# A change to a kernel

A Trainium2 kernel in Tile. Each change is traced through the code before it is run; then its result is given, and at the end why.

## The inputs

From the reference program:

~~~python
D_MODEL = 1024
BATCH = 1
SEQ = 256
DEPTH = 1
CHUNK = 64
Q_BLOCK = 128
ATT_WIDTH = D_MODEL // 2
ATT_HEAD_DIM = 64
ATT_HEADS = ATT_WIDTH // (2 * ATT_HEAD_DIM)
LRU_WIDTH = D_MODEL - ATT_WIDTH
LRU_BLOCKS = 8
LRU_BLOCK_DIM = LRU_WIDTH // LRU_BLOCKS
LRU_C = 8.0
CONV_WIDTH = 4
IN_COLS = 3 * ATT_WIDTH + 2 * LRU_WIDTH
N_EXPERTS = 32
TOP_K = 4
D_EXPERT = D_MODEL
SWIGLU_LIMIT = 7.0
SWIGLU_ALPHA = 1.702
EXPERT_BLOCK = 256
ALPHA = (2.0 * DEPTH) ** 0.25
BETA = (8.0 * DEPTH) ** -0.25
LN_EPS = 1e-5
SUBLN_EPS = 1e-5
kernel_name = "hybrid_diffattn_rglru_moe_deepnorm"
~~~

The reference program's inputs, by name, type and shape:

~~~text
x: float32 [1, 256, 1024]
ln0_g: float32 [1024]
ln0_b: float32 [1024]
w_in: float32 [1, 1024, 2560]
conv_w: float32 [1, 4, 512]
conv_b: float32 [1, 512]
w_rg_a: float32 [1, 8, 64, 64]
b_rg_a: float32 [1, 8, 64]
w_rg_x: float32 [1, 8, 64, 64]
b_rg_x: float32 [1, 8, 64]
lru_lambda: float32 [1, 512]
lam_q1: float32 [1, 64]
lam_k1: float32 [1, 64]
lam_q2: float32 [1, 64]
lam_k2: float32 [1, 64]
subln_g: float32 [1, 128]
w_out: float32 [1, 1024, 1024]
ln1_g: float32 [1, 1024]
ln1_b: float32 [1, 1024]
w_router: float32 [1, 1024, 32]
b_router: float32 [1, 32]
w_gu: float32 [1, 32, 1024, 2048]
b_gu: float32 [1, 32, 2048]
w_down: float32 [1, 32, 1024, 1024]
b_down: float32 [1, 32, 1024]
ln2_g: float32 [1, 1024]
ln2_b: float32 [1, 1024]
~~~

## The kernel

This version passes the check below. Parts that the changes do not touch are left out, as marked.

~~~python
import math
from contextlib import ExitStack
import concourse.bass as bass
import concourse.tile as tile
from concourse import mybir
from concourse._compat import with_exitstack
from concourse.masks import make_identity
F32 = mybir.dt.float32
F32R = mybir.dt.float32r
I32 = mybir.dt.int32
AF = mybir.ActivationFunctionType
OP = mybir.AluOpType
AX = mybir.AxisListType
ENG = mybir.EngineType
P = 128
D = 1024
T = 256
NT = T // P
KT = D // P
H = 4
NE = 32
CAP = 64
NX = 15
ALPHA = 2.0 ** 0.25
EPS = 1e-5
LAM_INIT = 0.8 - 0.6 * math.exp(-0.0)
BIG = 1e30
BIGGEST = 3.4028234663852886e38
NW1 = 6
LATE = 13
NPRE = 4
SLOTS = (0, 0, 0, 0, 2, 1, 0, 4, 0, 5)
NH = 6
NU = 4
FIN = (10, 12)
WARM = 9
SB = 4
LOP = ((0, 2, 3), (1, 3), (1, 3), (0, 1, 3), (0, 1, 2, 3), (0, 2), (1,))
RING = 1024
TKW = dict(schedule_with_timeline_sim=True)
GROUPS = [[e, e + 1] for e in range(0, NE, 2)]
@with_exitstack
def trunk(ctx, tc, x, ln0_g, ln0_b, w_in, conv_w, conv_b, w_rg_a, b_rg_a, w_rg_x, b_rg_x,
# ... lines 44 to 46 left out
    ctx.enter_context(tc.manual_schedule(engines={ENG.PE, ENG.SP}))
    V, A, PE, G, SP = nc.vector, nc.scalar, nc.tensor, nc.gpsimd, nc.sync
    PSUM = bass.MemoryType.PSUM
    keep = ctx.enter_context(tc.tile_pool(name="keep", bufs=1))
    wpool = ctx.enter_context(tc.tile_pool(name="wpool", bufs=NW1, reuse_waits="tile"))
    sb, sa, sr = ExitStack(), ExitStack(), ExitStack()
    pb = sb.enter_context(tc.tile_pool(name="pb", bufs=1, side="right"))
    pr = sr.enter_context(tc.tile_pool(name="pr", bufs=1, side="right"))
    pa = sa.enter_context(tc.tile_pool(name="pa", bufs=1))
    s1p, s2p = ExitStack(), ExitStack()
    psp = s1p.enter_context(tc.tile_pool(name="psp", bufs=4, space=PSUM, side="right"))
    pss = s2p.enter_context(tc.tile_pool(name="pss", bufs=2, space=PSUM))
    wpool2 = []
    def f32(ap):
        return ap.bitcast(F32)
    def ps1(name):
        return psp.tile([P, 512], F32, tag="ps", name=name)
    def ps2(name):
        return pss.tile([P, 2, 512], F32, tag="sc", name=name)
    acc = [keep.tile([P, D], F32, name=f"acc{t}") for t in range(NT)]
    def kunit(t, name, shape=(P, D)):
        return keep.tile(list(shape), F32, tag=f"K{t}", name=name)
    def unit(tag, name, shape=(P, 4, T), dtype=F32):
        return pa.tile(list(shape), dtype, tag=tag, name=name)
    def wtile(name, pool=0):
        return (wpool, *wpool2)[pool].tile([P, 4096], F32, tag=f"w{pool}", name=name)
    def load_in(c, parts=1, between=()):
        src = w_in[0][:, c * 512:(c + 1) * 512].rearrange("(j p) n -> p j n", p=P)
        ws = []
# ... lines 76 to 85 left out
    def load_out(c):
        ws = []
        ww = wtile(f"wout{c}").rearrange("p (h j n) -> p h j n", h=2, j=2)
        for h in range(2):
            w = ww[:, h]
            o = c * 512 + h * 256
            SP.dma_start(w, w_out[0][o:o + 256, :].rearrange("(j p) n -> p j n", p=P))
            ws.append(w)
        return ws
    def in_pair(c, jp):
        return win[c][jp // 2][:, 2 * (jp % 2):2 * (jp % 2) + 2]
    tmps = [pa.tile([P, 2, T], F32, tag="s", bufs=SB, name=f"xn{k2}") for k2 in range(SB)]
# ... lines 98 to 104 left out
    distm = pa.tile([P, 384], F32, name="distm")
    lamt = pa.tile([1, 6, 64], F32, tag="s", bufs=SB, name="lamt")
    lamr, lam2 = lamt[:, 0:4], lamt[:, 4:6]
    rows_d = pa.tile([16, P], F32, tag="rows", name="rows_d")
    rows_c = pa.tile([32, P], F32, tag="rows", name="rows_c")
    rows_1 = keep.tile([16, P], F32, name="rows_1")
    row_s = pa.tile([1, P], F32, name="row_s")
# ... lines 112 to 122 left out
    for dst, src in ((rows_c[0:16, :], conv_w[0].rearrange("w (b c) -> (w b) c", c=P)),
                     (rows_c[16:20, :], conv_b.rearrange("o (b c) -> (o b) c", c=P)),
                     (rows_c[20:24, :], b_rg_a[0].rearrange("(b two) d -> b (two d)", two=2)),
                     (rows_c[24:28, :], b_rg_x[0].rearrange("(b two) d -> b (two d)", two=2)),
                     (rows_c[28:32, :], lru_lambda.rearrange("o (b c) -> (o b) c", c=P))):
# ... lines 128 to 139 left out
    wr = pb.tile([P, KT, NE], F32, name="wr")
    SP.dma_start(wr.rearrange("p (d j) e -> p d (j e)", j=2), w_router[0].rearrange("(d p j) e -> p d (j e)", p=P, j=2))
    br = pb.tile([1, NE], F32, name="br")
    SP.dma_start(br, b_router)
    bgu = pa.tile([P, 2, 512], F32, tag="atto", name="bgu")
    bgs = [keep.tile([P, 512], F32R, name=f"bgu{i}") for i in range(2)]
# ... lines 146 to 150 left out
    nchunk = [0]
    W = {}
    seq = [(e, h) for e in range(NE - 2) for h in range(NH)]
    seq += [(NE - 2 + i // NU, i % NU) for i in range(2 * NU)]
    seq += [(e, h) for e in (NE - 2, NE - 1) for h in range(NU, NH)]
    def load_chunk():
        i = nchunk[0]
        nchunk[0] += 1
        e, h = seq[i]
        w = wtile(f"we{e}_{h}", SLOTS[i % len(SLOTS)])
        if h < NU:
            SP.dma_start(w, w_gu[0, e].rearrange("(d p j) n -> p d (j n)", p=P, j=2)[:, h])
            for j in range(2):
                W[e, 2 * h + j] = w[:, j * 2 * D:(j + 1) * 2 * D]
            return
        for g in range(2):
            s = w_down[0, e].rearrange("(g b p j) n -> p g b (j n)", g=2, p=P, j=2)[:, g, h - NU]
            c = KT + 2 * (h - NU) + g
            W[e, c] = w[:, g * 2 * D:(g + 1) * 2 * D]
            for q in (slice(0, D), slice(D, 2 * D)) if (i, g) == (len(seq) - 1, 1) else (slice(0, 2 * D),):
                SP.dma_start(W[e, c][:, q], s[:, q])
    def w_dn(e, m, j, c0, n):
        return W[e, KT + m % 2 * 2 + m // 2][:, j * D + c0:j * D + c0 + n]
    for _ in range(NPRE):
        load_chunk()
    ident = keep.tile([P, P], F32, name="ident")
    make_identity(nc, ident)
    warm = keep.tile([P, 1], F32, name="warm")
    eps_t = keep.tile([P, 1], F32, name="eps_t")
    V.memset(eps_t, EPS)
    zero_t = keep.tile([P, 1], F32, name="zero_t")
    V.memset(zero_t, 0.0)
    A.activation(warm, eps_t, AF.Sqrt)
    ones = keep.tile([P, P], F32, name="ones")
# ... lines 185 to 189 left out
    before = pb.tile([P, P], F32, name="before")
    G.memset(before, 1.0)
    G.affine_select(out=before, in_=before, pattern=[[1, P]], compare_op=OP.is_gt, fill=0.0,
                    base=0, channel_multiplier=-1)
    iota2 = keep.tile([P, 2, CAP], F32, name="iota2")
    G.iota(iota2, pattern=[[0, 2], [1, CAP]], base=1, channel_multiplier=0,
           allow_small_or_imprecise_dtypes=True)
    sq = {}
    def ln_var(st, name, pool):
        mv = pool.tile([P, 2], F32, tag="mv", bufs=2, name=f"mv_{name}")
        V.bn_aggr(mv, st)
        rs = pool.tile([P, 1], F32, tag="rs", bufs=2, name=f"rs_{name}")
        sq[name] = A.activation(rs, mv[:, 1:2], AF.Sqrt, bias=eps_t, scale=1.0)
        return mv, rs
    def ln_finish(st, name, pool):
        mv, rs = ln_var(st, name, pool)
        V.reciprocal(rs, rs)
        return mv, rs
    def split(hi, src, lo, eng=None, act=True):
        if act:
            A.activation(hi, src, AF.Copy)
        else:
            V.tensor_copy(hi, src)
        return (eng or V).tensor_sub(lo, src, f32(hi))
    def bcast_row(ps, rows, j, start=True, stop=True):
        PE.matmul(ps, ident[:16, j:j + 1].to_broadcast([16, P]), rows, start=start, stop=stop, skip_group_check=True)
    def pairs(ap):
        return ap.rearrange("p (d q j) -> p d j q", q=P, j=2)
    def small_transpose(dst, src, ps, rows):
        PE.matmul(ps[:, :rows], src, ident[:rows, :rows], start=True, stop=True)
        V.tensor_copy(dst, ps[:, :rows])
    def pieces(name):
        return [pr.tile([P, 1024], F32R, tag=tag, bufs=n, name=f"{tag}{name}") for tag, n in (("hi", 4), ("lo", 3))]
    halves = {}
    def f32hi(c, jp):
        halves[c, jp] = [t.rearrange("p (j n) -> p j n", j=2) for t in pieces(f"{c}_{jp}")]
        return halves[c, jp][0]
    def split_lo(c, jp):
        hi, lo = halves[c, jp]
        (G if jp in LOP[c] else V).tensor_sub(lo, in_pair(c, jp), f32(hi))
    def split_in(c):
        last = None
        for jp in range(4):
            hi, lo = [t.rearrange("p (j n) -> p j n", j=2) for t in pieces(f"{c}_{jp}")]
            i = split(hi, in_pair(c, jp), lo, G if jp in LOP[c] else V)
            halves[c, jp] = hi, lo
            if jp not in LOP[c]:
                last = i
        return last
    def split_out(c):
        for j in range(4):
            if (c, j) == (1, 3):
                hi = pr.tile([P, 1024], F32R, tag="hi", bufs=4, name="hio1_3")
                lo = keep.tile([P, D], F32R, tag="K1", name="loo1_3")
            else:
                hi, lo = pieces(f"o{c}_{j}")
            split(hi, wout[c][j // 2][:, j % 2], lo, G if j in LOP[5 + c] else V)
            halves[5 + c, j] = hi, lo
    lps = [ps2(f"lnb{i}") for i in range(2)]
    wps = [lps[1][:, i] for i in range(2)]
    def busy(n, ps=None):
        for i in range(n):
            PE.matmul(wps[0][:, :P] if ps is None else ps, ident, ident, start=True, stop=True)
    busy(WARM)
    gb = pa.tile([P, 2, KT], F32, name="gb")
    hold = pr.tile([P, 1024], F32R, tag="hi", bufs=4, name="hold")
    V.memset(f32(hold[:, 0:1]), 0.0)
    xh = pr.tile([P, KT, T], F32R, tag="xh", name="xh")
    pst = [psp.tile([P, 2, T], F32, tag="ps", name=f"xT{k2}") for k2 in range(4)]
    st0 = [pa.tile([P, 2, 6], F32, tag="st", bufs=2, name=f"st0_{t}") for t in range(NT)]
    def stats(t, h):
        V.bn_stats(st0[t][:, h], xt[t][:, h * 512:(h + 1) * 512])
    def rows_n(t, mv, rs):
        V.tensor_scalar(xt[t], xt[t], mv[:, 0:1], rs, op0=OP.subtract, op1=OP.mult)
        for k in range(KT):
            PE.transpose(pst[k // 2][:, k % 2, t * P:(t + 1) * P], xt[t][:, k * P:(k + 1) * P], ident)
    def lnb_rows(i, ks):
        for k in ks:
            bcast_row(lps[i][:, k // 4, k % 4 * P:(k % 4 + 1) * P], rows_d, i * KT + k, k % 4 == 0)
    def scaled(k2):
        tmp = tmps[k2]
# ... lines 271 to 281 left out
    def rest(k2):
        sl = slice(2 * k2, 2 * k2 + 2)
        return V.tensor_sub(xo[:, sl], tmps[k2], f32(xh[:, sl]))
    with tc.manual_schedule(engines={ENG.DVE, ENG.Activation}):
# ... lines 286 to 316 left out
    def passes(c, jp, j, k, m):
        hi, lo = halves[c, jp]
        ms = slice(m * P, (m + 1) * P)
        return (hi[:, j, ms], xh[:, k]), (hi[:, j, ms], xo[:, k]), (lo[:, j, ms], xh[:, k])
    def proj(c, ps, ks, ms=(0, 1, 2, 3)):
        for k in ks:
            for m in ms:
                for i, (a, b) in enumerate(passes(c, k // 2, k % 2, k, m)):
                    PE.matmul(ps[m // 2][:, m % 2], a, b, start=k == 0 and m % 2 == 0 and i == 0,
                              stop=k == KT - 1 and i == 2, skip_group_check=True)
    def pj(c):
        return [psp.tile([P, 2, T], F32, tag="ps", name=f"pj{c}_{h}") for h in range(2)]
# ... lines 329 to 331 left out
    ps = pj(0)
# ... lines 333 to 336 left out
    ps = pj(1)
# ... lines 338 to 346 left out
    lams = pa.tile([1, 2], F32, name="lams")
    lam1 = pa.tile([1, 1], F32, name="lam1")
    lam = pa.tile([P, 1], F32, name="lam")
    with tc.issue_after(ln_xo.ins):
        V.tensor_mul(lam2, lamr[:, 0::2, :], lamr[:, 1::2, :])
    V.tensor_reduce(lams, lam2, axis=AX.X, op=OP.add)
    A.activation(lams, lams, AF.Exp)
    V.tensor_sub(lam1, lams[:, 0:1], lams[:, 1:2])
    V.tensor_scalar(lam1, lam1, LAM_INIT, None, op0=OP.add)
    ps = ps2("ps_lam")[:, 0]
# ... lines 357 to 363 left out
    def scores(h):
# ... lines 365 to 370 left out
        s = pa.tile([P, 2, 384], F32, tag="s", bufs=SB, name=f"s{h}")
# ... lines 372 to 374 left out
        mx = pa.tile([P, 2, 2], F32, tag="mx", bufs=2, name=f"mx{h}")
        zs = pa.tile([P, 2, 2], F32, tag="zs", bufs=2, name=f"zs{h}")
# ... lines 377 to 395 left out
    pc = pa.tile([P, 8, 4], F32, name="pc")
# ... lines 397 to 409 left out
    csp = pa.tile([P, 4], F32, name="csp")
    e1 = pa.tile([P, 4], F32, name="e1")
    s1 = pa.tile([P, 4], F32, name="s1")
    z1 = pa.tile([P, 4], F32, name="z1")
    h1 = pa.tile([P, 4], F32, name="h1")
    ncsp = pa.tile([P, 4], F32, name="ncsp")
    V.scalar_tensor_tensor(e1, pc[:, 7], -1.0, pc[:, 7], op0=OP.mult, op1=OP.max)
    A.activation(e1, e1, AF.Exp, scale=-1.0)
    G.tensor_scalar(s1, e1, 2.0, None, op0=OP.add)
# ... lines 419 to 426 left out
    G.tensor_scalar(h1, h1, 2.0, None, op0=OP.mult)
    G.tensor_scalar(csp, pc[:, 7], -1.0, 0.0, op0=OP.mult, op1=OP.max)
    G.tensor_add(csp, csp, h1)
    G.tensor_scalar(ncsp, csp, 8.0, None, op0=OP.mult)
# ... lines 431 to 433 left out
    def values(ks):
        for k in ks:
            hi, lo = halves[2, k // 2]
            for t in range(NT):
                ts = slice(t * P, (t + 1) * P)
                for i, (a, b) in enumerate(((xh[:, k, ts], hi[:, k % 2]), (xo[:, k, ts], hi[:, k % 2]),
                                            (xh[:, k, ts], lo[:, k % 2]))):
                    PE.matmul(vps[t], a, b, start=k == 0 and i == 0, stop=k == KT - 1 and i == 2)
    def weights_t(h):
        ps = ps1(f"aT{h}")
        for i in range(3):
            PE.transpose(ps[:, i * P:(i + 1) * P], sm[h][:, 0, i * P:(i + 1) * P], ident)
        A.activation(sm[h][:, 1], ps[:, :384], AF.Copy)
# ... lines 447 to 455 left out
    for which, dst, bi in ((0, r_t, 5), (1, i_t, 6)):
        for h in range(2):
            ps = psp.tile([P, 2, T], F32, tag="ps", name=f"gate{which}_{h}")
# ... lines 459 to 477 left out
    V.scalar_tensor_tensor(th, a2, 1.0, th, op0=OP.add, op1=OP.mult)
# ... lines 479 to 482 left out
    two = keep.tile([P, 64], F32, name="two")
# ... lines 484 to 486 left out
    gsub = pa.tile([P, 1], F32, name="gsub")
    gb1 = keep.tile([P, 2, KT], F32, name="gb1")
    ps = ps1("gb1_ps")
    small_transpose(gsub, row_s, ps, 1)
    V.tensor_scalar(gsub, gsub, 1.0 - LAM_INIT, None, op0=OP.mult)
    ps = ps1("gb1_ps")
# ... lines 493 to 497 left out
    on = unit("U2", "on", (P, NT, H, P))
    ms = pa.tile([P, NT, H], F32, name="ms")
# ... lines 500 to 517 left out
    wrg = pb.tile([P, KT, NE], F32, name="wrg")
    wrb = pb.tile([P, KT, NE], F32, name="wrb")
    wsum = pb.tile([P, 2, NE], F32, name="wsum")
    cwb = pb.tile([P, 2, NE], F32, name="cwb")
# ... lines 522 to 525 left out
    atth = pa.tile([P, 4, T], F32R, tag="atth", name="atth")
    atto = pa.tile([P, 4, T], F32R, tag="atto", name="atto")
# ... lines 528 to 553 left out
    ps = ps2("cw_ps")[:, 0]
# ... lines 555 to 557 left out
    mix = [[ps1(f"mix{t}_{n}") for n in range(2)] for t in range(NT)]
    def out_mm(t, n, h, o, hl, first, last):
        ts, ns = slice(t * P, (t + 1) * P), slice(n * 512, (n + 1) * 512)
        for i, (a, b) in enumerate(((h[:, ts], hl[0][:, ns]), (o[:, ts], hl[0][:, ns]), (h[:, ts], hl[1][:, ns]))):
            PE.matmul(mix[t][n], a, b, start=first and i == 0, stop=last and i == 2)
# ... lines 563 to 566 left out
    def out_rec(t, n, js=range(4)):
        for j in js:
            out_mm(t, n, rech[:, j], reco[:, j], halves[6, j], False, j == 3)
    pgu, begun, picks = [], {}, {}
    sgu, smc = ExitStack(), ExitStack()
    def open_pgu():
        pgu.append(sgu.enter_context(tc.tile_pool(name="pgu", bufs=3, space=PSUM, reuse_waits="tile")))
    def begin_gu(e, bs=range(2), pk=None):
        ps = begun.setdefault(e, {})
        if not ps:
            picks[e] = keep.tile([P, 2, CAP], F32R, tag="pick", bufs=2, name=f"pick{e}")
            src = pk[:, :, None] if pk is not None else two.rearrange("p (g c) -> p g c", g=2)[:, :, e:e + 1]
            A.activation(picks[e], src.to_broadcast([P, 2, CAP]), AF.Copy)
        for b in bs:
            ps[b] = pgu[-1].tile([P, 512], F32, tag="gu", name=f"h{e}_{b}")
            PE.matmul(ps[b], picks[e].rearrange("p g w -> p (g w)"), bgs[b], start=True, stop=False,
                      skip_group_check=True)
    def hint(label, cond):
        tc.mark_branch_hint_location(label, cond, [ENG.PE])
    n1 = [kunit(t, f"n1_{t}") for t in range(NT)]
    rT = pr.tile([P, KT, T], F32, tag="xh", name="rT")
    sel = keep.tile([P, NT, NE], F32, name="sel")
    gate = keep.tile([P, NT, NE], F32, name="gate")
    posm = keep.tile([P, NT, NE], F32, name="posm")
    st1 = [pb.tile([P, 2, 6], F32, tag="st", bufs=2, name=f"st1_{t}") for t in range(NT)]
    def residual(t, n):
        ns = slice(n * 512, (n + 1) * 512)
        V.scalar_tensor_tensor(acc[t][:, ns], acc[t][:, ns], ALPHA, mix[t][n], op0=OP.mult, op1=OP.add)
        V.bn_stats(st1[t][:, n], acc[t][:, ns])
    def rows_t(t, n):
        ps = ps2(f"rT{t}_{n}")[:, 0] if t == 0 else ps1(f"rT{t}_{n}")
        for j in range(4):
            k = n * 4 + j
            PE.transpose(ps[:, j * P:(j + 1) * P], pairs(acc[t])[:, k // 2, k % 2], ident)
        return A.activation(rT[:, n * 4:n * 4 + 4, t * P:(t + 1) * P], ps.rearrange("p (j n) -> p j n", j=4), AF.Copy)
    def logits(t, ps, ks=range(KT)):
        for k in ks:
            PE.matmul(ps, rT[:, k, t * P:(t + 1) * P], wrg[:, k], start=k == 0, stop=k == KT - 1)
    def small(tag, t, n):
        return pb.tile([P, n], F32, tag=tag, bufs=2, name=f"{tag}{t}")
    L, rem = [], []
    def top4(t, ps, mv, rs):
        nm, lb = small("nm", t, 1), small("lb", t, NE)
        m, z = small("m8", t, 8), small("z", t, NE + 4)
        l, r = keep.tile([P, NE + 4], F32, name=f"L{t}"), keep.tile([P, 2], F32, name=f"rem{t}")
# ... lines 612 to 623 left out
    def normal(t, mv, rs, nm=None):
        if nm is None:
            V.tensor_scalar(n1[t], acc[t], mv[:, 0:1], rs, op0=OP.subtract, op1=OP.mult)
        else:
            A.activation(n1[t], acc[t], AF.Identity, bias=nm, scale=rs)
        G.memset(acc[t], 0.0)
# ... lines 630 to 654 left out
    def hot_tile(es, n, tag):
        return keep.tile([P, NT, n], F32, tag=f"S{tag}", name=f"S{es[0]}")
    def hot_rows(S, t, width, pm, eng):
        for i in range(S.shape[-1] // width):
            last = eng.tensor_scalar(S[:, t, i * width:(i + 1) * width], iota2[:, 0, 0:width], pm[:, t, i:i + 1],
                                     None, op0=OP.is_equal)
        return last
    def gather(es, width, pm, eng, tag):
        S = hot_tile(es, len(es) * width, tag)
        for t in range(NT):
            hot_rows(S, t, width, pm, eng)
        return S, [], tag
    def gather_ps(S, ps, k, t, start):
        n = S.shape[-1]
        PE.matmul(ps[:, (k % 4) * n:(k % 4 + 1) * n], pairs(n1[t])[:, k // 2, k % 2], S[:, t],
                  start=start, stop=t == NT - 1, skip_group_check=True)
    def gather_out(S, xg, ps, k):
        n = S.shape[-1]
        o, s = xg[:, k % 4], ps[:, (k % 4) * n:(k % 4 + 1) * n]
        g, b = gb1[:, 0, k:k + 1], gb1[:, 1, k:k + 1]
        if k >= 4:
            V.tensor_scalar(o, s, g, b, op0=OP.mult, op1=OP.add)
        else:
            A.activation(o, s, AF.Identity, bias=b, scale=g)
    def gather_tile(S, tag, half):
        return wk.tile([P, 4, S.shape[-1]], F32, tag=f"xg{tag}", bufs=2 if tag == "o" else 3, name=f"xg{half}")
    def gather_mm(S, xg, tag, half):
        xg.append(gather_tile(S, tag, half))
        ps = mc("xg_ps")
        ks = range(half * 4, half * 4 + 4)
        for k in ks:
            for t in range(NT):
                gather_ps(S, ps, k, t, t == 0)
        for k in ks:
            gather_out(S, xg[half], ps, k)
    pos = [ps1(f"pos{t}")[:, :NE] for t in range(NT)]
    cps = ps1("cnt_ps")
    spx = ExitStack()
    px = spx.enter_context(tc.tile_pool(name="px", bufs=1, space=PSUM, reuse_waits="tile"))
    xps = [px.tile([P, 512], F32, name="xg_ps0")] + [ps1("xg_ps1")] * 3
    S0 = hot_tile(GROUPS[0], 2 * CAP, "g")
    def placed(t):
        V.scalar_tensor_tensor(posm[:, t], pos[t], 1.0, sel[:, t], op0=OP.add, op1=OP.mult)
        return hot_rows(S0, t, CAP, posm, V)
# ... lines 699 to 709 left out
    cnt = keep.tile([P, NE], F32, name="cnt")
# ... lines 711 to 715 left out
    wk = loop.enter_context(tc.tile_pool(name="wk", bufs=2, side="right", reuse_waits="tile"))
# ... lines 717 to 723 left out
    for i in range(5):
        wpool2.append(ctx.enter_context(tc.tile_pool(name=f"wpool{i + 2}", bufs=1, reuse_waits="tile")))
        if i == 2:
            bd = wpool2[2].tile([P, 2 * D], F32, name="bd")
    for _ in range(len(SLOTS) - NPRE):
# ... lines 729 to 733 left out
    pdn = loop.enter_context(tc.tile_pool(name="pdn", bufs=1, space=PSUM, reuse_waits="tile", side="right"))
    pmc = [smc.enter_context(tc.tile_pool(name="pmc", bufs=3, space=PSUM, reuse_waits="tile", side="right"))]
    def mc(name):
        return pmc[-1].tile([P, 512], F32, tag="gu", name=name)
    def gu_mm(e, xg, o, mid=None):
        if e not in begun or len(begun[e]) < 2:
            begin_gu(e, [b for b in range(2) if b not in begun.get(e, {})])
        ps = begun.pop(e)
        order = [(k, b) for k in range(KT - 2) for b in range(2)]
        order += [(k, b) for b in range(2) for k in range(KT - 2, KT)]
        for i, (k, b) in enumerate(order):
            if mid:
                mid(i)
            for g in range(2):
                c0 = g * D + b * 512
                PE.matmul(ps[b][g * CAP:(g + 1) * CAP], xg[k // 4][:, k % 4, o:o + CAP],
                          W[e, k][:, c0:c0 + 512],
                          start=False, stop=k == KT - 1, skip_group_check=True)
        return ps
    def swiglu(e, ps, b, g):
        ns = slice(b * 256, (b + 1) * 256)
        l = wk.tile([P, 256], F32, tag="l", name=f"l{e}")
        s = wk.tile([P, 256], F32, tag="sg", name=f"sg{e}")
        V.tensor_scalar(g[:, ns], ps[b][:, 0::2], 7.0, None, op0=OP.min)
        A.activation(s, g[:, ns], AF.Sigmoid, scale=1.702)
        V.tensor_scalar(l, ps[b][:, 1::2], 7.0, -7.0, op0=OP.min, op1=OP.max)
        V.scalar_tensor_tensor(l, l, 1.0, g[:, ns], op0=OP.add, op1=OP.mult)
        V.tensor_mul(g[:, ns], l, s)
    def act_t(e, g, b, at):
        ps = mc(f"actT_ps{e}")
        gj = g[:, b * 256:(b + 1) * 256].rearrange("p (u j) -> p j u", j=2)
        for j in range(2):
            PE.transpose(ps[:, j * P:(j + 1) * P], gj[:, j], ident)
        A.activation(at, ps[:, :2 * P].rearrange("p (c n) -> p c n", c=2), AF.Copy)
    def gtile(e):
        return wk.tile([P, 512], F32, tag="g", bufs=1, name=f"g{e}")
    def down_mm(e, at, ps, c):
        b, g = c // 2, c % 2
        for j in range(2):
            for n in range(2):
                gs = slice((n + e) % 2 * CAP, (n + e) % 2 * CAP + CAP)
                PE.matmul(ps[n][gs], at[:, 2 * b + j, g * CAP:(g + 1) * CAP], w_dn(e, 2 * g + b, j, n * 512, 512),
                          start=c + j == 0, stop=c + j == 4, skip_group_check=True)
    def dtiles(e):
        return [pdn.tile([P, 512], F32, tag=f"dn{n}", name=f"y{e}_{n}") for n in range(2)]
    def ytile(e, n):
        return wk.tile([P, 512], F32, tag=f"y{n}", bufs=1, name=f"ysb{e}_{n}")
    def gate_rows(e):
        sg = wk.tile([P, NT, 3 * CAP], F32, tag="sgate", bufs=1, name=f"sgate{e}")
        for i in range(3):
            for t in range(NT):
                o = e + i % 2
                G.tensor_scalar(sg[:, t, i * CAP:(i + 1) * CAP], iota2[:, 0], posm[:, t, o:o + 1],
                                gate[:, t, o:o + 1], op0=OP.is_equal, op1=OP.mult)
        return sg
    def gate_t(e, sg):
        ps = mc(f"gt_ps{e}").rearrange("p (n t) -> p n t", n=2)
        for n in range(2):
            for t in range(NT):
                PE.transpose(ps[:, n, t * P:(t + 1) * P], sg[:, t, n * CAP:n * CAP + P], ident)
        gt = wk.tile([P, 2, T], F32, tag="gtT", bufs=1, name=f"gtT{e}")
        A.activation(gt, ps, AF.Copy)
        return gt
    def combine(t, n, y, gt, pp):
        PE.matmul(pp, gt[:, n, t * P:(t + 1) * P], y, start=True, stop=True)
        ns = slice(n * 512, (n + 1) * 512)
        V.tensor_add(acc[t][:, ns], acc[t][:, ns], pp)
    start = keep.tile([P, NE], F32, name="start")
    upto = keep.tile([P, NE], F32, name="upto")
    posx = keep.tile([P, NT, NE], F32, name="posx")
    todo_x = keep.tile([1, NX + 1], I32, name="todo_x")
    def plan():
        xs = wk.tile([P, NE], F32, tag="sg", name="xs")
        V.tensor_scalar(xs, cnt, float(CAP), None, op0=OP.is_gt)
        for j in range(2, T // CAP):
            V.scalar_tensor_tensor(xs, cnt, float(j * CAP), xs, op0=OP.is_gt, op1=OP.add)
        V.tensor_tensor_scan(upto, ones[:, :NE], xs, 0.0, op0=OP.mult, op1=OP.add)
        V.tensor_sub(start, upto, xs)
        for t in range(NT):
            V.scalar_tensor_tensor(posx[:, t], start, float(CAP), posm[:, t], op0=OP.mult, op1=OP.add)
        le = wk.tile([1, NX, NE], F32, tag="l", bufs=2, name="le")
        lst = wk.tile([1, NX + 1], F32, tag="pm", name="lst")
        V.tensor_tensor(le, upto[:1, None, :].to_broadcast([1, NX, NE]),
                        iota2[:1, 0, :NX, None].to_broadcast([1, NX, NE]), op=OP.is_lt)
        V.tensor_copy(lst[:, 0:1], upto[:1, NE - 1:])
        V.tensor_reduce(lst[:, 1:], le, axis=AX.X, op=OP.add)
        V.tensor_scalar(lst[:, 1:], lst[:, 1:], float(NE - 1), None, op0=OP.min)
        V.tensor_copy(todo_x, lst)
    def extra(i):
        key = f"x{i}"
        ex = nc.values_load(todo_x[0:1, i + 1:i + 2], engines=[ENG.SP], min_val=0, max_val=NE - 1)
        for h in range(NH):
            w = wtile(f"w{key}_{h}", SLOTS[nchunk[0] % len(SLOTS)] if i == 0 else 0)
            nchunk[0] += 1
            if h < NU:
                SP.dma_start(w, w_gu[0][bass.ds(ex, 1)].rearrange("o (d p j) n -> p (o d) (j n)", p=P, j=2)[:, h])
                for j in range(2):
                    W[key, 2 * h + j] = w[:, j * 2 * D:(j + 1) * 2 * D]
            else:
                src = w_down[0][bass.ds(ex, 1)].rearrange("o (g b p j) n -> p (o g) b (j n)", g=2, p=P, j=2)
                for g in range(2):
                    c = KT + 2 * (h - NU) + g
                    W[key, c] = w[:, g * 2 * D:(g + 1) * 2 * D]
                    SP.dma_start(W[key, c], src[:, g, h - NU])
        m = wk.tile([P, NE], F32, tag="mx", bufs=1, name=f"m{key}")
        V.tensor_scalar(m, upto, float(i), None, op0=OP.is_gt)
        V.scalar_tensor_tensor(m, start, float(i), m, op0=OP.is_le, op1=OP.mult)
        pm, gm = [wk.tile([P, NT], F32, tag=tag, bufs=1, name=f"{tag}{key}") for tag in ("pmx", "gmx")]
        for dst, src in ((pm, posx), (gm, gate)):
            tmp = wk.tile([P, NT, NE], F32, tag="l", bufs=2, name=f"t{key}")
            V.tensor_mul(tmp, src, m[:, None, :].to_broadcast([P, NT, NE]))
            V.tensor_reduce(dst, tmp, axis=AX.X, op=OP.add)
        V.tensor_scalar(pm, pm, -float((i + 1) * CAP), None, op0=OP.add)
        tmp = wk.tile([P, 2, NE], F32, tag="l", bufs=2, name=f"p{key}")
        pk = wk.tile([P, 2], F32, tag="pkx", bufs=1, name=f"pk{key}")
        V.tensor_mul(tmp, two.rearrange("p (g c) -> p g c", g=2), m[:, None, :].to_broadcast([P, 2, NE]))
        V.tensor_reduce(pk, tmp, axis=AX.X, op=OP.add)
        S = hot_tile([key], 2 * CAP, "g")[:, :, :CAP]
        sg = wk.tile([P, NT, 2 * CAP], F32, tag="sg", bufs=2, name=f"sgate{key}")
        for t in range(NT):
            V.tensor_scalar(S[:, t], iota2[:, 0], pm[:, t:t + 1], None, op0=OP.is_equal)
            V.tensor_scalar(sg[:, t].rearrange("p (n c) -> p n c", n=2), iota2, pm[:, t:t + 1], gm[:, t:t + 1],
                            op0=OP.is_equal, op1=OP.mult)
        xg = []
        for half in range(2):
            xg.append(gather_tile(S, "g", f"{key}_{half}"))
            ps = mc("xg_ps")
            ks = range(half * 4, half * 4 + 4)
            for k in ks:
# ... lines 863 to 866 left out
        ps = mc(f"gt_ps{key}")
        for t in range(NT):
            PE.transpose(ps[:, t * P:(t + 1) * P], sg[:, t], ident)
        gt = wk.tile([P, 2, T], F32, tag="gtT", bufs=1, name=f"gtT{key}")[:, 0]
        A.activation(gt, ps[:, :T], AF.Copy)
        begin_gu(key, pk=pk)
        h = gu_mm(key, xg, 0)
# ... lines 874 to 876 left out
        at = wk.tile([P, 4, P], F32, tag="actT", bufs=1, name=f"actT{key}")
        for b in range(2):
            act_t(key, g, b, at[:, 2 * b:2 * b + 2])
        ps = dtiles(key)[0]
        for c in range(4):
            b, g = c // 2, c % 2
            for j in range(2):
                for n in range(2):
                    PE.matmul(ps[n * CAP:(n + 1) * CAP], at[:, 2 * b + j, g * CAP:(g + 1) * CAP],
                              w_dn(key, 2 * g + b, j, n * 512, 512),
                              start=c + j == 0, stop=c + j == 4, skip_group_check=True)
        y = ytile(key, 0)
        A.activation(y, ps, AF.Copy)
        for t in range(NT):
            for n in range(2):
                ns = slice(n * CAP, (n + 1) * CAP)
                PE.matmul(fps[t][n], gt[ns, t * P:(t + 1) * P], y[ns], start=False, stop=True, skip_group_check=True)
    def extras(n, i=0):
        with tc.If(n > i, preferred_fallthrough_block=True, label=f"extra{i}"):
            extra(i)
            if i < NX - 1:
                extras(n, i + 1)
    where = {e: (i, j) for i, g in enumerate(GROUPS) for j, e in enumerate(g)}
    xgs = {0: (S0, [xg0], "g")}
    def need(i, eng, half):
        if i < len(GROUPS):
            es = GROUPS[i]
            if i not in xgs:
                xgs[i] = gather(es, CAP, posm[:, :, es[0]:es[-1] + 1], eng, "g")
            gather_mm(*xgs[i], half)
    def start_acc(n):
        w = bd
        ns = slice(n * 512, (n + 1) * 512)
        gT = wk.tile([NE + 1, T], F32, tag="l", name=f"gT{n}")
        ps = mc(f"gT{n}")
        for t in range(NT):
            PE.transpose(ps[:NE, t * P:(t + 1) * P], gate[:, t], ident)
        V.memset(gT[NE:NE + 1], ALPHA)
        V.tensor_copy(gT[:NE], ps[:NE, :T])
        pg = mc(f"g1_{n}")
        PE.matmul(pg, ones[:1], w[:1, D + n * 512:D + (n + 1) * 512], start=True, stop=True)
        for t in range(NT):
            tmp = gtile(f"x{n}_{t}")
            ab = mc(f"ab{n}_{t}")
            V.scalar_tensor_tensor(tmp, n1[t][:, ns], ALPHA, pg, op0=OP.mult, op1=OP.mult)
            PE.matmul(ab, gT[:, t * P:(t + 1) * P], w[:NE + 1, ns], start=True, stop=True)
            V.tensor_add(tmp, tmp, ab)
            V.tensor_add(acc[t][:, ns], acc[t][:, ns], tmp)
# ... lines 925 to 931 left out
    def ahead(e, h):
        while nchunk[0] < min(len(seq), NH * e + h + len(SLOTS)):
            load_chunk()
    def first(e, mid=None):
        gi, gj = where[e]
        ps = gu_mm(e, xgs[gi][1], gj * CAP, mid)
        ahead(e, NU)
        g = gtile(e)
        for b in range(2):
            swiglu(e, ps, b, g)
        return g
    def finish(t):
        if pend:
            for n in range(2):
                combine(t, n, pend[0][n], pend[1], mc(f"cb{e}_{n}"))
    pend = None
    for e in range(NE - 1):
        g = first(e, lambda i: e == 0 and i == 6 and need(0, V, 1))
        if e == 1:
            plan()
        finish(e % 2)
# ... lines 953 to 956 left out
        at = wk.tile([P, 4, P], F32, tag="actT", bufs=1, name=f"actT{e}")
# ... lines 958 to 967 left out
        if e < NE - 2:
            for j in range(4):
                down_mm(e, at, ps, j)
            ahead(e, NH)
# ... lines 972 to 977 left out
    pgu.append(loop.enter_context(tc.tile_pool(name="pend", bufs=2, space=PSUM, reuse_waits="tile")))
    pmc.append(pgu[-1])
    pfin = loop.enter_context(tc.tile_pool(name="pfin", bufs=1, space=PSUM, reuse_waits="tile"))
    fps = [[pfin.tile([P, 512], F32, tag=f"fin{t}_{n}", name=f"fin{t}_{n}") for n in range(2)] for t in range(NT)]
    def fin(t, a, b, ns=range(2), start=False, stop=False):
        for n in ns:
            PE.matmul(fps[t][n], a if a is ident else a[:, n, t * P:(t + 1) * P],
                      b[n] if a is not ident else b[:, n * 512:(n + 1) * 512],
                      start=start, stop=stop, skip_group_check=True)
# ... lines 987 to 989 left out
    nx = nc.values_load(todo_x[0:1, 0:1], engines=[ENG.PE, ENG.DVE, ENG.Activation, ENG.SP], min_val=0, max_val=NX)
# ... lines 991 to 994 left out
    gt = gate_t(e, sg)
    at2 = wk.tile([P, 4, P], F32, tag="xgg", bufs=3, name=f"actT{e}")
# ... lines 997 to 1002 left out
    for j in range(4):
        down_mm(e, at2, ps, j)
    of = out.rearrange("b (t p) d -> p (b t) d", p=P)
# ... lines 1006 to 1008 left out
    for t in range(NT):
        fin(t, gt, y, stop=True)
    extras(nx)
    lnw = wtile("lnc", 5)
    lnc = [lnw[:, i * D:(i + 1) * D] for i in range(2)]
    for i, row in enumerate((ln2_g, ln2_b)):
        SP.dma_start(lnc[i], row.to_broadcast([P, D]))
    st2 = [wk.tile([P, 2, 6], F32, tag="st2", name=f"st2_{t}") for t in range(NT)]
    def scaled_rows(t, n):
        ns = slice(n * 512, (n + 1) * 512)
        mv, rs = ln2[t]
        V.scalar_tensor_tensor(acc[t][:, ns], fps[t][n], mv[:, 0:1], lnc[0][:, ns], op0=OP.subtract, op1=OP.mult)
        V.scalar_tensor_tensor(acc[t][:, ns], acc[t][:, ns], rs, lnc[1][:, ns], op0=OP.mult, op1=OP.add)
    with tc.manual_schedule(engines={ENG.DVE, ENG.Activation}):
# ... lines 1023 to 1030 left out
        ns = slice(512, 1024)
        mv, rs = ln2[1]
        nm = wk.tile([P, 1], F32, bufs=1, name="nm")
# ... lines 1034 to 1038 left out
        A.activation(a, fps[1][1], AF.Identity, bias=nm, scale=rs)
# ... lines 1040 to 1045 left out
        ns = slice(n * 512, (n + 1) * 512)
        SP.dma_start(of[:, t, ns], acc[t][:, ns])
    loop.close()
_INS = ['x', 'ln0_g', 'ln0_b', 'w_in', 'conv_w', 'conv_b', 'w_rg_a', 'b_rg_a', 'w_rg_x', 'b_rg_x',
        'lru_lambda', 'lam_q1', 'lam_k1', 'lam_q2', 'lam_k2', 'subln_g', 'w_out', 'ln1_g', 'ln1_b',
        'w_router', 'b_router', 'w_gu', 'b_gu', 'w_down', 'b_down', 'ln2_g', 'ln2_b']
_OUTS = [((1, 256, 1024), 'float32')]
def kernel(**inputs):
# ... lines 1054 to 1060 left out
    for name in _INS:
        a = _np.ascontiguousarray(inputs[name])
        arrays[f"in_{name}_dram"] = a
        args.append(nc.dram_tensor(f"in_{name}_dram", a.shape, _mybir.dt.from_np(a.dtype), kind="ExternalInput").ap())
    for i, (shape, dtype) in enumerate(_OUTS):
        dt = _mybir.dt.from_np(_np.dtype(dtype))
        args.append(nc.dram_tensor(f"out_{i}_dram", shape, dt, kind="ExternalOutput").ap())
# ... lines 1068 to 1072 left out
~~~

## The check

Each version is built for the chip and then run in the instruction-level simulator with its race detector on. The run must end, and the outputs must be finite and agree with the reference within bounds. A version can fail by a data race, a semaphore race, a deadlock, NaN or inf, wrong values, a read of memory that it has not written, or a refusal by the build. The simulator fills memory that was never written with NaN and refuses most reads of bytes that still belong to an earlier tile. Tile gives a tile its slot at its first write; tiles of one tag take their slots in the order in which the code first writes them, while other ready work may be reordered; a deadlock over slots is found when the kernel is built.

## Change 1, to the kernel above

~~~diff
--- before.py
+++ after.py
@@ -20,14 +20,17 @@
 H = 4
 NE = 32
 CAP = 64
+OCAP = 32
 NX = 15
+FIXED = 4
+WIDE = 12
 ALPHA = 2.0 ** 0.25
 EPS = 1e-5
 LAM_INIT = 0.8 - 0.6 * math.exp(-0.0)
 BIG = 1e30
 BIGGEST = 3.4028234663852886e38
 NW1 = 6
-LATE = 13
+LATE = 21
 NPRE = 4
 SLOTS = (0, 0, 0, 0, 2, 1, 0, 4, 0, 5)
 NH = 6
@@ -153,18 +156,32 @@
     seq = [(e, h) for e in range(NE - 2) for h in range(NH)]
     seq += [(NE - 2 + i // NU, i % NU) for i in range(2 * NU)]
     seq += [(e, h) for e in (NE - 2, NE - 1) for h in range(NU, NH)]
+    def by_register(ex):
+        return (w_gu[0][bass.ds(ex, 1)].rearrange("o (d p j) n -> p (o d) (j n)", p=P, j=2),
+                w_down[0][bass.ds(ex, 1)].rearrange("o (g b p j) n -> p (o g) b (j n)", g=2, p=P, j=2))
+    rows = {}
+    def rows_of(e):
+        if e not in rows:
+            if e < FIXED:
+                rows[e] = (w_gu[0, e].rearrange("(d p j) n -> p d (j n)", p=P, j=2),
+                           w_down[0, e].rearrange("(g b p j) n -> p g b (j n)", g=2, p=P, j=2))
+            else:
+                rows[e] = by_register(nc.values_load(who[0][0:1, e:e + 1], engines=[ENG.SP], min_val=0, max_val=NE - 1))
+        return rows[e]
+    who = []
     def load_chunk():
         i = nchunk[0]
         nchunk[0] += 1
         e, h = seq[i]
         w = wtile(f"we{e}_{h}", SLOTS[i % len(SLOTS)])
+        gu, down = rows_of(e)
         if h < NU:
-            SP.dma_start(w, w_gu[0, e].rearrange("(d p j) n -> p d (j n)", p=P, j=2)[:, h])
+            SP.dma_start(w, gu[:, h])
             for j in range(2):
                 W[e, 2 * h + j] = w[:, j * 2 * D:(j + 1) * 2 * D]
             return
         for g in range(2):
-            s = w_down[0, e].rearrange("(g b p j) n -> p g b (j n)", g=2, p=P, j=2)[:, g, h - NU]
+            s = down[:, g, h - NU]
             c = KT + 2 * (h - NU) + g
             W[e, c] = w[:, g * 2 * D:(g + 1) * 2 * D]
             for q in (slice(0, D), slice(D, 2 * D)) if (i, g) == (len(seq) - 1, 1) else (slice(0, 2 * D),):
@@ -571,11 +588,16 @@
     sgu, smc = ExitStack(), ExitStack()
     def open_pgu():
         pgu.append(sgu.enter_context(tc.tile_pool(name="pgu", bufs=3, space=PSUM, reuse_waits="tile")))
+    swapped = {}
+    def at_place(name, e):
+        if e >= FIXED:
+            return swapped[name]
+        return {"pos": posm, "gate": gate, "two": two.rearrange("p (g c) -> p g c", g=2)}[name]
     def begin_gu(e, bs=range(2), pk=None):
         ps = begun.setdefault(e, {})
         if not ps:
             picks[e] = keep.tile([P, 2, CAP], F32R, tag="pick", bufs=2, name=f"pick{e}")
-            src = pk[:, :, None] if pk is not None else two.rearrange("p (g c) -> p g c", g=2)[:, :, e:e + 1]
+            src = pk[:, :, None] if pk is not None else at_place("two", e)[:, :, e:e + 1]
             A.activation(picks[e], src.to_broadcast([P, 2, CAP]), AF.Copy)
         for b in bs:
             ps[b] = pgu[-1].tile([P, 512], F32, tag="gu", name=f"h{e}_{b}")
@@ -783,8 +805,8 @@
         for i in range(3):
             for t in range(NT):
                 o = e + i % 2
-                G.tensor_scalar(sg[:, t, i * CAP:(i + 1) * CAP], iota2[:, 0], posm[:, t, o:o + 1],
-                                gate[:, t, o:o + 1], op0=OP.is_equal, op1=OP.mult)
+                G.tensor_scalar(sg[:, t, i * CAP:(i + 1) * CAP], iota2[:, 0], at_place("pos", e)[:, t, o:o + 1],
+                                at_place("gate", e)[:, t, o:o + 1], op0=OP.is_equal, op1=OP.mult)
         return sg
     def gate_t(e, sg):
         ps = mc(f"gt_ps{e}").rearrange("p (n t) -> p n t", n=2)
@@ -798,19 +820,58 @@
         PE.matmul(pp, gt[:, n, t * P:(t + 1) * P], y, start=True, stop=True)
         ns = slice(n * 512, (n + 1) * 512)
         V.tensor_add(acc[t][:, ns], acc[t][:, ns], pp)
-    start = keep.tile([P, NE], F32, name="start")
-    upto = keep.tile([P, NE], F32, name="upto")
-    posx = keep.tile([P, NT, NE], F32, name="posx")
-    todo_x = keep.tile([1, NX + 1], I32, name="todo_x")
+    star = wk.tile([P, NE], F32, tag="star", bufs=1, name="star")
+    start = wk.tile([P, NE], F32, tag="start", bufs=1, name="start")
+    upto = wk.tile([P, NE], F32, tag="upto", bufs=1, name="upto")
+    posx = wk.tile([P, NT, NE], F32, tag="posx", bufs=1, name="posx")
+    todo_x = wk.tile([1, NX + 1], I32, tag="todo_x", bufs=1, name="todo_x")
     def plan():
+        def tmp(n=1):
+            return wk.tile([P, n, NE], F32, tag="l", bufs=2, name="tmp")
+        m8 = wk.tile([P, 8], F32, tag="mx", bufs=1, name="m8")
+        V.max(m8, cnt[:, FIXED:])
+        V.memset(star[:, :FIXED], 0.0)
+        V.tensor_scalar(star[:, FIXED:], cnt[:, FIXED:], m8[:, 0:1], None, op0=OP.is_equal)
+        t0 = tmp()[:, 0]
+        V.tensor_tensor_scan(t0, ones[:, :NE], star, 0.0, op0=OP.mult, op1=OP.add)
+        V.scalar_tensor_tensor(star, t0, 1.0, star, op0=OP.is_le, op1=OP.mult)
+        it = iota2[:1, 0, :NE]
+        lst = wk.tile([1, NE + 1], F32, tag="pm", name="lst")
+        t0 = tmp()[:1, 0]
+        V.tensor_scalar(t0, it, -1.0, float(WIDE + 1), op0=OP.mult, op1=OP.add)
+        V.tensor_mul(t0, t0, star[:1])
+        V.scalar_tensor_tensor(lst[:, :NE], it, -1.0, t0, op0=OP.add, op1=OP.add)
+        t0 = tmp()[:1, 0]
+        V.tensor_mul(t0, it, star[:1])
+        V.tensor_reduce(lst[:, NE:], t0, axis=AX.X, op=OP.add)
+        V.tensor_scalar(lst[:, WIDE:WIDE + 1], lst[:, NE:], -1.0, None, op0=OP.add)
+        V.tensor_copy(lst[:, NE:], m8[:1, 0:1])
+        who.append(wk.tile([1, NE + 1], I32, tag="who", bufs=1, name="who"))
+        V.tensor_copy(who[0], lst)
+        sw = star[:, None, :].to_broadcast([P, 2, NE])
+        for name in ("pos", "gate", "two"):
+            src = at_place(name, 0)
+            dst = swapped[name] = wk.tile([P, 2, NE], F32, tag=f"{name}_s", bufs=1, name=f"{name}_s")
+            d = tmp(2)
+            V.tensor_sub(d, src[:, :, WIDE:WIDE + 1].to_broadcast([P, 2, NE]), src)
+            V.tensor_mul(d, d, sw)
+            V.tensor_add(dst, src, d)
+            d = tmp(2)
+            V.tensor_mul(d, src, sw)
+            V.tensor_reduce(dst[:, :, WIDE], d, axis=AX.X, op=OP.add)
+    def plan_rest():
         xs = wk.tile([P, NE], F32, tag="sg", name="xs")
-        V.tensor_scalar(xs, cnt, float(CAP), None, op0=OP.is_gt)
+        past = wk.tile([P, NE], F32, tag="l", bufs=2, name="past")
+        V.scalar_tensor_tensor(past, star, -float(OCAP), cnt, op0=OP.mult, op1=OP.add)
+        V.tensor_scalar(xs, past, float(CAP), None, op0=OP.is_gt)
         for j in range(2, T // CAP):
-            V.scalar_tensor_tensor(xs, cnt, float(j * CAP), xs, op0=OP.is_gt, op1=OP.add)
+            V.scalar_tensor_tensor(xs, past, float(j * CAP), xs, op0=OP.is_gt, op1=OP.add)
         V.tensor_tensor_scan(upto, ones[:, :NE], xs, 0.0, op0=OP.mult, op1=OP.add)
         V.tensor_sub(start, upto, xs)
+        V.tensor_scalar(xs, start, float(CAP), -float(CAP), op0=OP.mult, op1=OP.add)
+        V.scalar_tensor_tensor(xs, star, -float(OCAP), xs, op0=OP.mult, op1=OP.add)
         for t in range(NT):
-            V.scalar_tensor_tensor(posx[:, t], start, float(CAP), posm[:, t], op0=OP.mult, op1=OP.add)
+            V.tensor_add(posx[:, t], posm[:, t], xs)
         le = wk.tile([1, NX, NE], F32, tag="l", bufs=2, name="le")
         lst = wk.tile([1, NX + 1], F32, tag="pm", name="lst")
         V.tensor_tensor(le, upto[:1, None, :].to_broadcast([1, NX, NE]),
@@ -821,20 +882,19 @@
         V.tensor_copy(todo_x, lst)
     def extra(i):
         key = f"x{i}"
-        ex = nc.values_load(todo_x[0:1, i + 1:i + 2], engines=[ENG.SP], min_val=0, max_val=NE - 1)
+        gu, down = by_register(nc.values_load(todo_x[0:1, i + 1:i + 2], engines=[ENG.SP], min_val=0, max_val=NE - 1))
         for h in range(NH):
             w = wtile(f"w{key}_{h}", SLOTS[nchunk[0] % len(SLOTS)] if i == 0 else 0)
             nchunk[0] += 1
             if h < NU:
-                SP.dma_start(w, w_gu[0][bass.ds(ex, 1)].rearrange("o (d p j) n -> p (o d) (j n)", p=P, j=2)[:, h])
+                SP.dma_start(w, gu[:, h])
                 for j in range(2):
                     W[key, 2 * h + j] = w[:, j * 2 * D:(j + 1) * 2 * D]
             else:
-                src = w_down[0][bass.ds(ex, 1)].rearrange("o (g b p j) n -> p (o g) b (j n)", g=2, p=P, j=2)
                 for g in range(2):
                     c = KT + 2 * (h - NU) + g
                     W[key, c] = w[:, g * 2 * D:(g + 1) * 2 * D]
-                    SP.dma_start(W[key, c], src[:, g, h - NU])
+                    SP.dma_start(W[key, c], down[:, g, h - NU])
         m = wk.tile([P, NE], F32, tag="mx", bufs=1, name=f"m{key}")
         V.tensor_scalar(m, upto, float(i), None, op0=OP.is_gt)
         V.scalar_tensor_tensor(m, start, float(i), m, op0=OP.is_le, op1=OP.mult)
@@ -843,7 +903,7 @@
             tmp = wk.tile([P, NT, NE], F32, tag="l", bufs=2, name=f"t{key}")
             V.tensor_mul(tmp, src, m[:, None, :].to_broadcast([P, NT, NE]))
             V.tensor_reduce(dst, tmp, axis=AX.X, op=OP.add)
-        V.tensor_scalar(pm, pm, -float((i + 1) * CAP), None, op0=OP.add)
+        V.tensor_scalar(pm, pm, -float(i * CAP), None, op0=OP.add)
         tmp = wk.tile([P, 2, NE], F32, tag="l", bufs=2, name=f"p{key}")
         pk = wk.tile([P, 2], F32, tag="pkx", bufs=1, name=f"pk{key}")
         V.tensor_mul(tmp, two.rearrange("p (g c) -> p g c", g=2), m[:, None, :].to_broadcast([P, 2, NE]))
@@ -854,9 +914,9 @@
             V.tensor_scalar(S[:, t], iota2[:, 0], pm[:, t:t + 1], None, op0=OP.is_equal)
             V.tensor_scalar(sg[:, t].rearrange("p (n c) -> p n c", n=2), iota2, pm[:, t:t + 1], gm[:, t:t + 1],
                             op0=OP.is_equal, op1=OP.mult)
-        xg = []
+        xgt = ytile(key, 0).rearrange("p (h k c) -> p h k c", h=2, k=4)
+        xg = [xgt[:, half] for half in range(2)]
         for half in range(2):
-            xg.append(gather_tile(S, "g", f"{key}_{half}"))
             ps = mc("xg_ps")
             ks = range(half * 4, half * 4 + 4)
             for k in ks:
@@ -867,7 +927,7 @@
         ps = mc(f"gt_ps{key}")
         for t in range(NT):
             PE.transpose(ps[:, t * P:(t + 1) * P], sg[:, t], ident)
-        gt = wk.tile([P, 2, T], F32, tag="gtT", bufs=1, name=f"gtT{key}")[:, 0]
+        gt = wk.tile([P, T], F32, tag="gto", bufs=1, name=f"gtT{key}")
         A.activation(gt, ps[:, :T], AF.Copy)
         begin_gu(key, pk=pk)
         h = gu_mm(key, xg, 0)
@@ -877,7 +937,7 @@
         at = wk.tile([P, 4, P], F32, tag="actT", bufs=1, name=f"actT{key}")
         for b in range(2):
             act_t(key, g, b, at[:, 2 * b:2 * b + 2])
-        ps = dtiles(key)[0]
+        ps = mc(f"y{key}")
         for c in range(4):
             b, g = c // 2, c % 2
             for j in range(2):
@@ -885,12 +945,71 @@
                     PE.matmul(ps[n * CAP:(n + 1) * CAP], at[:, 2 * b + j, g * CAP:(g + 1) * CAP],
                               w_dn(key, 2 * g + b, j, n * 512, 512),
                               start=c + j == 0, stop=c + j == 4, skip_group_check=True)
-        y = ytile(key, 0)
+        y = ytile(key, 1)
         A.activation(y, ps, AF.Copy)
         for t in range(NT):
             for n in range(2):
                 ns = slice(n * CAP, (n + 1) * CAP)
                 PE.matmul(fps[t][n], gt[ns, t * P:(t + 1) * P], y[ns], start=False, stop=True, skip_group_check=True)
+    wide = {}
+    def at_wide(label, *parts):
+        with tc.If(wide["n"] > CAP, preferred_fallthrough_block=True, label=label):
+            for part in parts:
+                part()
+    def wide_begin():
+        e = WIDE
+        pm = wk.tile([P, NT, 1], F32, tag="pm", name="pmw")
+        V.tensor_scalar(pm, at_place("pos", e)[:, :, e:e + 1], -float(CAP), None, op0=OP.add)
+        xg = gather([e], OCAP, pm, V, "o")
+        for half in range(2):
+            gather_mm(*xg, half)
+        sg = wk.tile([P, NT, P], F32, tag="sg", name="sgatew")
+        for t in range(NT):
+            V.tensor_scalar(sg[:, t, :OCAP], iota2[:, 0, 0:OCAP], pm[:, t, 0:1], at_place("gate", e)[:, t, e:e + 1],
+                            op0=OP.is_equal, op1=OP.mult)
+            V.tensor_copy(sg[:, t, OCAP:].rearrange("p (g c) -> p g c", c=OCAP),
+                          sg[:, t, None, :OCAP].to_broadcast([P, P // OCAP - 1, OCAP]))
+        ps = mc("gtw_ps")
+        for t in range(NT):
+            PE.transpose(ps[:, t * P:(t + 1) * P], sg[:, t], ident)
+        gt = wk.tile([P, T], F32, tag="gto", bufs=1, name="gtTw")
+        A.activation(gt, ps[:, :T], AF.Copy)
+        pick = wk.tile([P, 2, P], F32R, tag="l", name="pickw")
+        V.memset(f32(pick), 0.0)
+        for b in range(2):
+            V.tensor_copy(pick[:, b].rearrange("p (g b c) -> p b g c", g=2, b=2)[:, b], picks[e][:, :, :OCAP])
+        h = mc("hw")
+        for b in range(2):
+            PE.matmul(h, pick[:, b], bgs[b], start=b == 0, stop=False, skip_group_check=True)
+        wide.update(xg=xg[1], gt=gt, h=h)
+    def wide_mm(d):
+        for k in (2 * d, 2 * d + 1):
+            for g in range(P // OCAP):
+                PE.matmul(wide["h"][g * OCAP:(g + 1) * OCAP], wide["xg"][k // 4][:, k % 4], W[WIDE, k][:, g * 512:(g + 1) * 512],
+                          start=False, stop=k == KT - 1, skip_group_check=True)
+    def wide_act():
+        wide["g"] = wk.tile([P, 256], F32, tag="go", bufs=1, name="gw")
+        swiglu("w", [wide["h"]], 0, wide["g"])
+    def wide_down():
+        ng, n = P // OCAP, 256
+        ao = wk.tile([P, 2, P], F32, tag="l", name="actTw")
+        act_t("w", wide["g"], 0, ao)
+        ps = mc("yw_ps")
+        for k in range(KT):
+            for g in range(ng):
+                m, j = k // 2, k % 2
+                PE.matmul(ps[g * OCAP:(g + 1) * OCAP, :n], ao[:, j, m * OCAP:(m + 1) * OCAP],
+                          w_dn(WIDE, m, j, g * n, n), start=k == 0, stop=k == KT - 1, skip_group_check=True)
+        y = wk.tile([P, n], F32, tag="l", name="yw")
+        A.activation(y, ps[:, :n], AF.Copy)
+        for g in range(ng):
+            gs, ns = slice(g * OCAP, (g + 1) * OCAP), slice(g * n, (g + 1) * n)
+            pp = mc(f"cbw{g}").rearrange("p (t n) -> p t n", t=NT)
+            for t in range(NT):
+                PE.matmul(pp[:, t], wide["gt"][gs, t * P:(t + 1) * P], y[gs, :], start=True, stop=True,
+                          skip_group_check=True)
+            for t in range(NT):
+                V.tensor_add(acc[t][:, ns], acc[t][:, ns], pp[:, t])
     def extras(n, i=0):
         with tc.If(n > i, preferred_fallthrough_block=True, label=f"extra{i}"):
             extra(i)
@@ -902,7 +1021,7 @@
         if i < len(GROUPS):
             es = GROUPS[i]
             if i not in xgs:
-                xgs[i] = gather(es, CAP, posm[:, :, es[0]:es[-1] + 1], eng, "g")
+                xgs[i] = gather(es, CAP, at_place("pos", es[0])[:, :, es[0]:es[-1] + 1], eng, "g")
             gather_mm(*xgs[i], half)
     def start_acc(n):
         w = bd
@@ -946,9 +1065,19 @@
                 combine(t, n, pend[0][n], pend[1], mc(f"cb{e}_{n}"))
     pend = None
     for e in range(NE - 1):
-        g = first(e, lambda i: e == 0 and i == 6 and need(0, V, 1))
+        if e == WIDE:
+            at_wide("wide", wide_begin)
+        g = first(e, lambda i: (e == 0 and i == 6 and need(0, V, 1),
+                                e == WIDE and i in (4, 8, 12) and at_wide(f"wide{i}", lambda: wide_mm(i // 4 - 1))))
+        if e == WIDE:
+            at_wide("wide16", lambda: wide_mm(3), wide_act)
         if e == 1:
             plan()
+        if e == FIXED:
+            plan_rest()
+        if e == WIDE - 1:
+            wide["n"] = nc.values_load(who[0][0:1, NE:NE + 1], engines=[ENG.PE, ENG.DVE, ENG.Activation],
+                                       min_val=0, max_val=T)
         finish(e % 2)
         if e % 2 == 0:
             sg = gate_rows(e)
@@ -968,6 +1097,8 @@
         if e < NE - 2:
             for j in range(4):
                 down_mm(e, at, ps, j)
+            if e == WIDE:
+                at_wide("wide_down", wide_down)
             ahead(e, NH)
         if e % 2:
             pend = [ytile(e, n) for n in range(2)], gt
@@ -1000,6 +1131,7 @@
         down_mm(e - 1, at, ps, j)
         if todo:
             todo.pop(0)()
+    extras(nx)
     for j in range(4):
         down_mm(e, at2, ps, j)
     of = out.rearrange("b (t p) d -> p (b t) d", p=P)
@@ -1008,7 +1140,6 @@
     V.tensor_copy(y[1], ps[1])
     for t in range(NT):
         fin(t, gt, y, stop=True)
-    extras(nx)
     lnw = wtile("lnc", 5)
     lnc = [lnw[:, i * D:(i + 1) * D] for i in range(2)]
     for i, row in enumerate((ln2_g, ln2_b)):
~~~

### Trace

1. Hunks in order.
- Constants: OCAP=32, FIXED=4, WIDE=12; LATE 13→21.
- `load_chunk`: sources come from `rows_of(e)`. From e=4 the index is an SP register read from `who`.
- `at_place`: positions, gates and picks from e=4 come from `swapped`; used by `begin_gu`, `gate_rows`, `need`.
- `plan`: `star`, `who` and `swapped` are built. `start/upto/posx/todo_x` move from `keep` to `wk`.
- `plan_rest`: overflow counts with star's 32 extra rows removed.
- `extra`: xg in tag y0, gt in `gto`, result in `mc`, y in y1.
- `wide_*`: new conditional blocks at e=12, with tags xgo, So, gto, go, l, sg, pm and `mc` banks.
- Loop hooks; `extras(nx)` moves ahead of expert 31's down matmuls.

2. Is `who[0]` filled before `rows_of` indexes it? Ten chunks are loaded first. `ahead(e,h)` loads while `nchunk < 6e+h+10`. In `first(1)` the limit is 20, so the last chunk is 19 = (3,1). `plan()` follows. `ahead(1,6)` stops at 21 = (3,3). Chunk 24 = (4,0) is first requested by `ahead(2,4)`, limit 26, after `who.append`. Closed by `if e < FIXED`.

3. Is the permutation right? `it` is 1..32. At star s (it=s+1), `t0 = 13-it = 12-s`, and `lst = it-1+t0 = 12`. Elsewhere `lst = it-1`. Then `lst[WIDE] = sum(it*star)-1 = s`. With s=12 it stays 12. Ties: the scan counts inclusively and `is_le 1.0` keeps the first only. `lst[NE]` carries the sum until `V.tensor_copy(lst[:, NE:], m8[:1, 0:1])`, after its last use. All 33 entries are written before the copy to I32.

4. `swapped`: dst = src + (src[12]-src)·star, then column 12 = sum(src·star). Shapes are [P,2,32] throughout. Integer positions remain exact; gates change by rounding at most. The star is never below 4 because `star[:, :FIXED]` is zero. Each of the three tiles is written in full by `V.tensor_add(dst, src, d)`. Tag "l" has two buffers; at most two temporaries live together. Legal VectorE operands in SBUF.

5. Extra positions. `xs = start*64-64-32*star`, and `pm = posx - i*64`. For i=start and an ordinary expert, positions 65..128 give 1..64, which `iota2` (base 1) matches. For star, 97..160 give 1..64. The old formula had `(i+1)*CAP` with no -64, so the two agree. `past` tested against 64, 128, 192 gives the matching block counts. `plan_rest` runs at e=4, before the `todo_x` load for `nx`.

6. Wide gather: `pm = pos-64` matched to 1..32 picks rows 65..96. `gather` makes S [P,2,32]; two halves fill xgo's two buffers. `sg` is 32 columns plus three copies = 128, all written before the transpose, so gt has the same rows at partitions 0, 32, 64, 96.

7. Wide bias and gate-up. `pick[:, b]` is [P,128] with (g,b,c) order, memset to zero before the copies. Quarter q=2g+b receives `bgs[b]`. `wide_mm` writes `h[q*32:(q+1)*32]` from `W[..., q*512:...]`; the ordinary code uses `c0=g*1024+b*512`, the same column. The first bias matmul has start=True over all 128 rows × 512; the later ones add. The Trainium skill places output tiles at 0/32/64/96, and these are column tiles in one bank, disjoint by quadrant.

8. Trips: i=4 does k=0,1; i=8 k=2,3; i=12 k=4,5; `wide16` k=6,7. All eight k occur once; stop falls on 7. `picks[12]` is read in `wide_begin`; its early `begin_gu` lies in left-out loop lines.

9. Weight lifetime. `first(12)` calls `ahead(12,4)`, limit 86, which writes chunks 82..85. Chunk 85 uses SLOTS[5]=1, a one-buffer pool, which holds chunk 75=(12,3), that is k=6,7. `wide16` reads those after that DMA in code order. Is this a cycle? The load of 85 waits for 75's release, and the release covers every accessor including `wide_mm(3)`. Those matmuls need xg, h and chunk 75, none of which comes from chunk 85, and `wide["n"]` names PE, DVE and Activation only, so SP is not in the branch. The wait is one way. It does need the scheduler to place an SP load, written before a conditional unit, after that unit; this is the tight place.

10. Wide down. `ao[:, j, m*32:...]` has K=128 and `w_dn(12,m,j,g*256,256)`; the outputs are four quadrants, each with its own start at k=0. The hook stands before `ahead(e, NH)`. The combine matmuls use K=32 row tiles at 0,32,64,96, each g in its own `mc` tile, so different row tiles do not share a live bank. The two t halves of a bank use start=True without later adds, which is harmless as the Trainium skill says bits, not data, are cleared. DVE adds to `acc` follow by data dependence.

11. PSUM: `hw` holds one of pmc's three banks from `wide_begin` through `wide16`; `first` takes none besides it. `wide_down` uses them one after another. pgu 3 + pmc 3 + pdn 2 = 8 banks, unchanged.

12. Moved extras. Chunks 190 and 191, (31,4) and (31,5), lie in pool 0 and are read later by `down_mm(e, at2, ...)`. Extra 0 takes SLOTS[2..7] = 0,0,2,1,0,4, whose older tiles are gate-up chunks already consumed: 182, 183, 186 for pool 0. Extra 1 wants six pool-0 tiles. Two of six slots stay held; four can serve h=0..3, and h=4 can follow the gate-up matmuls' release of h=0. No wait on 190 is forced if any free slot may be given. A fixed rotation would make it wait, but slots are assigned at first write.

13. Other tags there: at2 is in xgg, and extra no longer uses xgg. Outer gt is in gtT; extra uses gto. Outer y31 is written after extras. Expert 31's pdn banks are avoided by `mc`; in `pend` (two banks) xg, gt, h0/h1, transposes and y succeed one another. `fps` needs its start=True earlier; `todo` is popped before, its entries left out.

14. Space: about 5 KiB of new `wk` tags against some removed from `keep`; no total can be formed.

15. No certain fault follows. The riskiest access is `wide_mm(3)` on chunk 75 with chunk 85 already requested; the release over all accessors and SP's absence from the branch close it. The forecast is a pass, with a slot deadlock at the build as the main alternative.

Verdict before the run: it passes the check (chance of passing: 62 in 100).

### Result

The version deadlocked.

~~~text
DeadlockException: Deadlock detected!
Tile wx0_0_5965 (needed by I-5954, BassTileConditionalBlock from kernel.py::1014) is waiting for a slot of tag 'w0' of pool 'wpool' (bufs=6); only 2 of that tag's slots are held (by we31_4_5789, we31_5_5792), but this control-flow block can't start until as many are free as its body uses.
If the tiles on a line above must be live at the same time, raise bufs= for their tag or give some of them another tag.
  line 1199, in kernel: with _tile.TileContext(nc, **TKW) as tc:
~~~

## Trying a fix

The message says that `wx0_0` waits for tag `w0` of `wpool` (`bufs=6`), that `we31_4` and `we31_5` hold two slots, and that the conditional block needs free all the slots its body uses. `extra(1)` and later extras put all six `wtile` loads in pool 0, nested inside the first `tc.If`, so six are needed and four are free. The two holders are chunks 190 and 191; their last readers are `down_mm(e, at2, ps, j)`, which the change left after the moved `extras(nx)`. PE keeps code order, so neither side can go first. Step 12 counted slots tile by tile, not for the whole block. A repair can finish those reads before the block. Moving the call just past that loop does so and keeps it before the `y` drain.

~~~diff
--- before.py
+++ after.py
@@ -1132,7 +1132,7 @@
         if todo:
             todo.pop(0)()
-    extras(nx)
     for j in range(4):
         down_mm(e, at2, ps, j)
+    extras(nx)
     of = out.rearrange("b (t p) d -> p (b t) d", p=P)
     y = [ytile(e, n) for n in range(2)]
~~~

Both holders are released by the down matmuls ahead of the block, so all six `w0` slots can be free. The `dn0` and `dn1` results stay live across the block, but the extras now use `mc`, and `y0` and `y1` of expert 31 are first written afterwards. The remaining risk is another tag held across the block, likely in left-out lines, or a wrong value that the deadlock hid. A pass is more likely than not. Chance of passing: 77 in 100.

The patched version passed the check.

The run confirms that the block can be ordered once expert 31's down matmuls stand before it, and that the outputs then pass; the patched version was not run on a chip. The patch cures the fault for the check. It gives up placing the extras ahead of those matmuls, but keeps them before `V.tensor_copy(y[1], ps[1])`. The pool choice `else 0` in `extra` may be another place to mend.

## Why change 1 failed

The deciding rule comes from the message: a "control-flow block can't start until as many are free as its body uses". Alone, `extra(0)` takes three `w0` tiles, which the free slots could serve; the later trips, nested in the same `tc.If`, raise the need. The message leaves four of the six slots free, and three would serve `extra(0)`, so the nested trips must be counted; whether as a sum or by the largest trip is not shown. The kernel before the change had the same `else 0`, protected by `extras(nx)` standing after expert 31's down matmuls.

On a chip. The build stops while the instructions are being ordered, so no program exists and nothing reaches a chip.

The trace in hindsight. Step 12 went wrong, at the right place and with the right count: "Two of six slots stay held; four can serve h=0..3, and h=4 can follow the gate-up matmuls' release of h=0." It let a release inside the body supply slots that have to be free before the block starts. Tile's `If` is scheduled as one discrete unit, and the printed code gave the rest: `else 0` with `NH = 6`, and the recursive `extras(n, i + 1)` inside the `with`.

Step 12 also closed on whether "any free slot may be given" or a rotation holds; neither decides. Step 15 then named step 9's chunk 75, with chunk 85 already requested, as the riskiest access, and kept a slot deadlock at the build only as the main alternative. The patched version leaves step 9's lines alone and passes, so that order was not the fault. The limits 20, 26 and 86, chunk 75 in pool 1 and the `SLOTS` offsets stand.

To carry over. When a conditional block stands ahead of instructions that cannot run before it and that still read older tiles, compare for each tag the slots left free, together with those that tiles used in the body already hold (as `acc` does at `wide_down`), with the slots that the whole body uses, nested blocks included and at most the tag's `bufs` (the patched body still writes far more than six `w0` tiles and passes), and do not count on releases inside the body to replace slots held outside it.
